# A change to a kernel

A Trainium2 kernel in raw Bass. Each change is traced through the code before it is run; then its result is given, and at the end why.

## The inputs

From the reference program:

~~~python
D_MODEL = 1024
BATCH = 1
SEQ = 256
DEPTH = 2
N_META = 16
Q_BLOCK = 128
ROPE_THETA = 500000.0
RMS_EPS = 1e-6
MLA_HEADS = 8
MLA_NOPE = 64
MLA_ROPE = 32
MLA_V = 64
MLA_Q_RANK = 384
MLA_KV_RANK = 256
DIFF_HEADS = 4
DIFF_DH = 64
DIFF_ROPE = DIFF_DH // 4
D_FF = -(-(8 * D_MODEL) // (3 * 256)) * 256
COL_Q_LAT = MLA_Q_RANK
COL_KV_LAT = MLA_KV_RANK
COL_K_ROPE = MLA_ROPE
COL_DIFF_Q = DIFF_HEADS * 2 * DIFF_DH
COL_DIFF_K = DIFF_HEADS * 2 * DIFF_DH
COL_DIFF_V = DIFF_HEADS * 2 * DIFF_DH
COL_GATE_A = D_MODEL
COL_GATE_B = D_MODEL
IN_COLS = COL_Q_LAT + COL_KV_LAT + COL_K_ROPE + COL_DIFF_Q + COL_DIFF_K + COL_DIFF_V + COL_GATE_A + COL_GATE_B
kernel_name = "hybrid_mla_diffattn_gated_block"
_drawn_inputs = setup_inputs
def setup_inputs(seed: int = 0) -> dict:
    key = jax.random.key(seed)
    ks = jax.random.split(key, 20)
    f32 = jnp.float32
    def w(k, shape, fan_in):
        return jax.random.normal(k, shape, f32) * (fan_in ** -0.5)
    def gain(k, shape):
        return 1.0 + 0.02 * jax.random.normal(k, shape, f32)
    return {
        "x": jax.random.normal(ks[0], (BATCH, SEQ, D_MODEL), f32),
        "meta_tokens": jax.random.normal(ks[1], (N_META, D_MODEL), f32),
        "norm_mix_pre": gain(ks[2], (DEPTH, D_MODEL)),
        "norm_mix_post": gain(ks[3], (DEPTH, D_MODEL)),
        "norm_ffn_pre": gain(ks[4], (DEPTH, D_MODEL)),
        "norm_ffn_post": gain(ks[5], (DEPTH, D_MODEL)),
        "w_in": w(ks[6], (DEPTH, D_MODEL, IN_COLS), D_MODEL),
        "mla_q_norm": gain(ks[7], (DEPTH, MLA_Q_RANK)),
        "mla_kv_norm": gain(ks[8], (DEPTH, MLA_KV_RANK)),
        "mla_w_uq": w(ks[9], (DEPTH, MLA_Q_RANK, MLA_HEADS * (MLA_NOPE + MLA_ROPE)), MLA_Q_RANK),
        "mla_w_ukv": w(ks[10], (DEPTH, MLA_KV_RANK, MLA_HEADS * (MLA_NOPE + MLA_V)), MLA_KV_RANK),
        "w_o_mla": w(ks[11], (DEPTH, MLA_HEADS * MLA_V, D_MODEL), MLA_HEADS * MLA_V),
        "diff_lambda": 0.1 * jax.random.normal(ks[12], (DEPTH, 4, DIFF_DH), f32),
        "diff_subln": gain(ks[13], (DEPTH, 2 * DIFF_DH)),
        "w_o_diff": w(ks[14], (DEPTH, DIFF_HEADS * 2 * DIFF_DH, D_MODEL), DIFF_HEADS * 2 * DIFF_DH),
        "w_out": w(ks[15], (DEPTH, D_MODEL, D_MODEL), D_MODEL),
        "w_gate_up": w(ks[16], (DEPTH, D_MODEL, 2 * D_FF), D_MODEL),
        "w_down": w(ks[17], (DEPTH, D_FF, D_MODEL), D_FF),
    }
def setup_inputs(seed=0):
    import zlib
    import numpy as np
    out = dict(_drawn_inputs(seed))
    spreads = {}
    factors = {'norm_ffn_post': 3.379,
     'mla_q_norm': 8.0,
     'mla_kv_norm': 7.302,
     'diff_lambda': 8.0,
     'diff_subln': 7.788}
    for name, (base, spread) in spreads.items():
        noise = np.random.default_rng([zlib.crc32(name.encode()), seed]).standard_normal(out[name].shape)
        drawn = base * np.exp(spread * noise) if base else spread * noise
        out[name] = __import__('jax').numpy.asarray(drawn.astype(out[name].dtype))
    for name, factor in factors.items():
        out[name] = (out[name] * factor).astype(out[name].dtype)
    return out
~~~

## The kernel

This version passes the check below. Parts that the changes do not touch are left out, as marked.

~~~python
import concourse.bass as bass
from concourse import mybir
from contextlib import ExitStack
import math
import numpy as np
P = 128
D_MODEL, SEQ, DEPTH, N_META = 1024, 256, 2, 16
TOK = SEQ + N_META
MLA_HEADS, NOPE, ROPE, MLA_V = 8, 64, 32, 64
Q_RANK, KV_RANK = 384, 256
DIFF_HEADS, DIFF_DH = 4, 64
DIFF_ROPE = DIFF_DH // 4
D_FF = -(-(8 * D_MODEL) // (3 * 256)) * 256
THETA, EPS = 500000.0, 1e-6
MLA_SCALE = 1.0 / math.sqrt(NOPE + ROPE)
DIFF_SCALE = 1.0 / math.sqrt(DIFF_DH)
LAM_INIT = [0.8 - 0.6 * math.exp(-0.3 * l) for l in range(DEPTH)]
MASKED = -1e30
KC = D_MODEL // P
QC, KVC = Q_RANK // P, KV_RANK // P
FC = D_FF // P
HW = NOPE + ROPE
# ... lines 23 to 26 left out
RING, RAW, AHEAD, BANKS = 8, 4, 6, 4
EXTRA = 2
# ... lines 29 to 38 left out
def first_map(u):
    return 2 * u if u < DIFF_HEADS else u + DIFF_HEADS
def token_chunks(t0):
# ... lines 42 to 48 stand in the diff
        "gate": [1] * 16, "oa": [2] * 4, "ob": [2] * 4, "out": [1] * 8, "gu": [1] * (2 * FC),
        "down": [0, 0, 0, 1] * KC}
TURNS = [("uq", 0), ("dv", 0), ("uq", 1), ("dv", 1), ("uq", 2), ("dv", 2), ("ukv", 0), ("dv", 3), ("ukv", 1)]
# ... lines 52 to 55 left out
G_MIXPRE, G_MIXPOST, G_FFNPRE, G_FFNPOST, G_Q, G_KV, G_SUB = 0, 8, 16, 24, 32, 35, 37
GAINS = 38
GAIN_COLS = 80
FIRST = 4
# ... lines 60 to 64 left out
class Plan:
    def __init__(self):
        self.slot, self.tile, self.name_of = {}, {}, []
        self.slot_done, self.tile_done = [], []
        done = 0
        for l in range(DEPTH):
            order = [(n, i) for n in ("lat", "dq", "dk") for i in range(len(ends_of(l, n)))] + TURNS
            order += [(n, i) for n in ("gate", "oa", "ob", "out", "gu", "down") for i in range(len(ends_of(l, n)))]
            for name, i in order:
                self.slot[l, name, i] = len(self.slot_done)
                for _ in range(ends_of(l, name)[i]):
                    done += 1
                    self.tile[l, name, sum(self.name_of[t] == (l, name) for t in range(len(self.name_of)))] = len(self.tile_done)
                    self.name_of.append((l, name))
                    self.tile_done.append(done)
                if ends_of(l, name)[i] == 0:
# ... lines 81 to 86 stand in the diff
            i = t - self.tile[l, name, 0]
            if name == "gu":
                b = i if i < BANKS + EXTRA else i % BANKS
# ... lines 90 to 95 left out
        self.sq0, self.add0, self.sq_place, self.sq_free = {}, {}, {}, {}
        s = a = 0
        users = []
        for l in range(DEPTH):
            for k in range(NORMS):
                if k in CHUNKS and (l or k != PRE_MIX):
# ... lines 102 to 108 stand in the diff
                        users.append(("sum", K) if last else ("add", a))
                    s += CHUNKS[k]
def build_trunk(nc: bass.Bass, xT, x_rows, first_weights, weights, lam_in, consts, gain_rows, out):
    f32, f32r, bf16 = mybir.dt.float32, mybir.dt.float32r, mybir.dt.bfloat16
    ALU, ACT, AX = mybir.AluOpType, mybir.ActivationFunctionType, mybir.AxisListType
    plan = Plan()
    ctx = ExitStack()
    with ctx:
        base = -(-nc.sbuf_base // 32) * 32
# ... lines 118 to 124 left out
        (w_raw, w_hi, w_lo, x_sb, hh, hl, y, rstd_h, rstd_q, acc, sq, rc_d, rs_d, rc_q, rs_q,
         cst, identb, maskb, small, lat, tres), at = place(base, [
            ("w_raw", [P, RAW, SLOT], f32), ("w_hi", [P, RING, SLOT], f32r), ("w_lo", [P, RING, SLOT], f32r),
            ("x_sb", [P, GAIN_COLS + KC * TOK], f32), ("h_hi", [P, KC, TOK], f32r), ("h_lo", [P, KC, TOK], f32r),
            ("y", [P, KC, TOK], f32),
            ("rstd_h", [P, TOK], f32), ("rstd_q", [P, TOK], f32), ("acc", [P, 2, TOK], f32), ("sq", [P, 2, TOK], f32),
# ... lines 131 to 137 stand in the diff
        gain = x_sb[:, 0:DEPTH * GAINS].rearrange("p (l g) -> p l g", l=DEPTH)
        rstd_kv = tres
        att0 = at
        (q_t, dqk, v_tok, gates), at = place(att0, [
            ("q_t", [P, MLA_HEADS, TOK], f32), ("dqk_t", [P, 8, TOK], f32),
            ("v_tok", [P, 3, 1024], f32), ("gates", [P, 16, TOK], f32)])
# ... lines 144 to 155 left out
        (pm,), _ = place(lat_tmp_at, [("pm", [16, 3, 256], f32)])
        (maskmb,), _ = place(gates_last_at, [("maskmb", [16, 256], bf16)])
        rot = {"dq": b_t, "dk": gates[:, 8:12, :], "uq": gates[:, 6:8, :]}
        q_rot = gates[:, 4:6, :]
# ... lines 160 to 173 left out
        cos_d, sin_d, cos_m, sin_m = (cst[:, P + TOK * i:P + TOK * (i + 1)] for i in range(4))
# ... lines 175 to 180 left out
        rec = [small[:, 32 + 12 * i:44 + 12 * i] for i in range(2)]
        mx = [small[:, 56 + 4 * i:60 + 4 * i] for i in range(2)]
        sm = [small[:, 64 + 4 * i:68 + 4 * i] for i in range(2)]
        mxm = small[0:16, 72:88]
        lamp = small[:, 92:96]
# ... lines 186 to 191 stand in the diff
        lam_raw = gates.rearrange("p a b -> p (a b)")[:, 12 * TOK:12 * TOK + 4 * DEPTH * DIFF_DH]
        ps = [ctx.enter_context(nc.psum_tensor(f"bank{i}", [P, 512], f32)) for i in range(8)]
        def sem(name):
            return ctx.enter_context(nc.semaphore(name))
        piece_in = [sem(f"piece_in{q}") for q in range(len(PIECES))]
        rows_in, row_squared = sem("rows_in"), sem("row_squared")
        piece_hi, piece_lo = sem("piece_hi"), sem("piece_lo")
        raw_in = [sem(f"raw_in{i}") for i in range(RAW)]
# ... lines 200 to 206 stand in the diff
        norm_sum, norm_std, norm_rec, norm_bc, norm_ready = (sem(n) for n in ("norm_sum", "norm_std", "norm_rec", "norm_bc", "norm_ready"))
        r_ready, h_hi, h_lo = sem("r_ready"), sem("h_hi_ready"), sem("h_lo_ready")
        lat_ready_hi, lat_ready_lo = sem("lat_hi_ready"), sem("lat_lo_ready")
        rope_in, rope_done, kr_ready = sem("rope_in"), sem("rope_done"), sem("kr_ready")
        k_copied, q_placed = sem("k_copied"), sem("q_placed")
        v_ready, v_copied = sem("v_ready"), sem("v_copied")
        v_padded, probs_padded = sem("v_padded"), sem("probs_padded")
        meta_half, meta_scores, meta_shift, meta_exp = (sem(n) for n in ("meta_half", "meta_scores", "meta_shift", "meta_exp"))
        meta_probs, meta_pt, meta_copied = sem("meta_probs"), sem("meta_pt"), sem("meta_copied")
        scores_ready, negmax_ready, exp_ready, probs_ready = (sem(n) for n in ("scores_ready", "negmax_ready", "exp_ready", "probs_ready"))
        pt_ready, pt_copied, pv_ready, out_hi, out_copied = (sem(n) for n in ("pt_ready", "pt_copied", "pv_ready", "out_hi", "out_copied"))
        od_squared, od_ready, od_hi_ready, od_lo_ready = sem("od_squared"), sem("od_ready"), sem("od_hi_ready"), sem("od_lo_ready")
        sig_ready, mix_ready, mix_hi, mix_lo = sem("sig_ready"), sem("mix_ready"), sem("mix_hi"), sem("mix_lo")
        gain_rows_in, r_turned, r_tok_ready = sem("gain_rows_in"), sem("r_turned"), sem("r_tok_ready")
        o_done, o_summed, o_biased, o_rooted, o_scaled, o_inverse, o_ready = (
            sem(n) for n in ("o_done", "o_summed", "o_biased", "o_rooted", "o_scaled", "o_inverse", "o_ready"))
        silu_done, ff_prod, ff_hi_ready, ff_lo_ready = sem("silu_done"), sem("ff_prod"), sem("ff_hi_ready"), sem("ff_lo_ready")
        block = ctx.enter_context(nc.Block())
        def piece_of(w, a, b):
# ... lines 226 to 231 stand in the diff
            return N_META if b >= 2 * DEPTH - 1 else 0
        @block.sync
        def _(sp):
            def load(n, width, i=None, per=0):
# ... lines 236 to 238 left out
                src = weights[bass.ds(m * P, P), 0:width] if i is not None else weights[m * P:(m + 1) * P, 0:width]
# ... lines 240 to 280 left out
        def _(act):
# ... lines 282 to 343 left out
            for l in range(DEPTH):
                t0, K0 = T0(l), NORMS * l
                S = lambda name, i=0: plan.slot[l, name, i]
                TL = lambda name, i=0: plan.tile[l, name, i]
# ... lines 348 to 351 left out
                for i in range(6):
                    split(S("lat") + i + HI_AHEAD)
# ... lines 354 to 360 stand in the diff
                                   scale=gain[:, l, G_Q + i:G_Q + i + 1]).then_inc(lat_ready_hi, 1)
                    if i < QC:
# ... lines 363 to 369 left out
                act.wait_ge(rope_done, 4 * l + 1)
                act.activation(k_t[64:96, :, :], krope[64:96, None, :].to_broadcast([32, MLA_HEADS, TOK]), ACT.Copy).then_inc(kr_ready, 1)
                for n in range(S("dq") + 4, S("dk") + 4):
# ... lines 373 to 385 stand in the diff
                    if g == 0:
                        act.wait_ge(v_padded, l + 1)
                    for c, (a, b) in enumerate(KEYS):
                        n = b - a
                        if g == 0:
                            act.activation(v_tok[0:n, c, 0:512], ps[4 + c][0:n, :], ACT.Copy).then_inc(v_copied, 1)
                        else:
# ... lines 393 to 402 stand in the diff
                def hi_out(u):
                    if u < DIFF_HEADS:
# ... lines 405 to 409 left out
                def pt_evac(u):
                    act.wait_ge(pt_ready, UNITS * l + u + 1)
                    b = u % 2
                    act.activation(pt[:, b, :], ps[6][:, 0:PT_COLS], ACT.Copy).then_inc(pt_copied, 1)
                for i in range(16):
                    u = i - 4
                    if u < 0:
# ... lines 417 to 428 stand in the diff
                    if u >= 1:
                        hi_out(u - 1)
# ... lines 431 to 439 left out
                        act.wait_ge(out_copied, UNITS * l + 4)
                        act.activation(b_t[:, :, t0:], od[:, :, t0:], ACT.Square).then_inc(od_squared, 1)
# ... lines 442 to 448 stand in the diff
                for i in range(2, 4):
                    split(S("oa") + i + HI_AHEAD)
                    for d in range(2 * i - 4, 2 * i - 2):
                        act.wait_ge(od_ready, DIFF_HEADS * l + d + 1)
                        act.activation(od_hi[:, d, t0:], od[:, d, t0:], ACT.Copy, scale=gsub[:, l:l + 1]).then_inc(od_hi_ready, 1)
                def square_tile(K, t, m):
# ... lines 455 to 461 stand in the diff
                        square(K, m, ps[bank_of(t)][:, t0:TOK], t0)
                def mix_split(m):
                    act.wait_ge(mix_ready, KC * l + m + 1)
                    act.activation(hh[:, m, t0:], gates[:, 8 + m, t0:], ACT.Copy).then_inc(mix_hi, 1)
# ... lines 466 to 475 left out
                def pair(j, i=None, first=False):
                    s, t = S("gu") + 2 * j, TL("gu") + 2 * j
                    per = 0 if i is None else RING
                    o = 0 if i is None else per * i
                    p = 0 if i is None else 4 * i
                    J = FC * l + j
# ... lines 482 to 488 stand in the diff
                    split(s + 1 + HI_AHEAD, i, per)
                def hi_ff(j, i=None):
# ... lines 491 to 493 left out
                    src = pbuf[:, j % 2, t0:] if i is None else pbuf[:, j % 2:j % 2 + 1, t0:]
# ... lines 495 to 518 left out
            for c in range(2):
# ... lines 520 to 524 left out
                act.wait_ge(o_biased, c + 1)
                act.activation(o_std[:, c:c + 1], o_sum[:, 2 * c + 1:2 * c + 2], ACT.Sqrt, bias=o_bias[:, c:c + 1], scale=1.0 / D_MODEL).then_inc(o_rooted, 1)
# ... lines 527 to 533 stand in the diff
                    pool.tensor_tensor(acc[:, K % 2, t0:], acc[:, K % 2, t0:], sq[:, plan.sq_place[K, c], t0:], ALU.add).then_inc(sq_added, 1)
            def rope_add(l, i, dst, src):
                if i == 0:
                    pool.wait_ge(sq_added, plan.add0[NORMS * l + NKV] + KVC - 1)
                else:
                    pool.wait_ge(rope_done, 4 * l + i)
# ... lines 540 to 548 left out
            for l in range(DEPTH):
# ... lines 550 to 552 left out
                rope_add(l, 0, krope[64:96, :], b_t[64:96, 0, :])
                pool.wait_ge(rope_done, 4 * l + 1)
# ... lines 555 to 569 stand in the diff
                def product(j, i=None):
                    o = 0 if i is None else RING * i
# ... lines 572 to 578 stand in the diff
                product(0)
                product(1)
# ... lines 581 to 587 left out
        def _(dve):
            steps = [0]
            def step(ins):
                steps[0] += 1
                ins.then_inc(dve_step, 1)
                return steps[0]
            def after(v):
                dve.wait_ge(dve_step, v)
# ... lines 596 to 608 left out
            def take(K, bank, dst, t0):
                dve.wait_ge(norm_bc, K + 1)
                dve.tensor_copy(dst[:, t0:], ps[bank][:, 64 + t0:64 + TOK]).then_inc(norm_ready, 1)
            def evac(t, dst, factor, rows=slice(0, P), t0=0):
                dve.wait_ge(pe_done, plan.tile_done[t])
                dve.tensor_tensor(dst, ps[bank_of(t)][rows, t0:TOK], factor, ALU.mult).then_inc(tile_free, 1)
            def lo_part(b, c, g, l, t0):
                dve.wait_ge(h_hi, KC * b + c + 1)
                dve.scalar_tensor_tensor(out=hl[:, c, t0:], in0=r[:, c, t0:], scalar=gain[:, l, g + c:g + c + 1],
# ... lines 618 to 641 stand in the diff
            dve.memset(eps, EPS).then_inc(const_ready, 1)
            dve.memset(ones, 1.0)
# ... lines 644 to 662 left out
            recip(PRE_MIX, 0)
# ... lines 664 to 670 stand in the diff
                dve.reduce_sum(lamp, prod, AX.X).then_inc(lam_ready, 1)
# ... lines 672 to 680 left out
            for l in range(DEPTH):
                t0, K0 = T0(l), NORMS * l
                S = lambda name, i=0: plan.slot[l, name, i]
                TL = lambda name, i=0: plan.tile[l, name, i]
# ... lines 685 to 695 left out
                for i in range(5):
                    c0 = t0 if i < QC else 0
                    if i >= 2 or l:
                        K = K0 + NQ if i < QC else K0 + NKV
# ... lines 700 to 714 left out
                dve.wait_ge(pe_done, plan.tile_done[t])
# ... lines 716 to 723 stand in the diff
                    if st == "dq":
                        dve.wait_ge(rope_done, 4 * l + 1)
                    for i in range(4):
                        split(S(st) + i + AHEAD)
                        t = TL(st) + i
                        dve.wait_ge(pe_done, plan.tile_done[t])
                        v = step(dve.tensor_tensor(b[:, i, c0:], ps[bank_of(t)][:, c0:TOK], rs_d[:, c0:], ALU.mult))
# ... lines 731 to 745 stand in the diff
                    if st != "ukv":
                        split(S(st, i) + AHEAD)
                    if st == "dv":
# ... lines 749 to 772 stand in the diff
                    return [(4, 0, 0), (5, 1, 2)] if u < DIFF_HEADS else [(4 + u % 2, u % 2, 0)]
                def negmax(u):
# ... lines 775 to 787 stand in the diff
                    e = unit_maps(u)[0][1]
# ... lines 789 to 792 left out
                    ins = dve.tensor_scalar(e_t[:, e, A0:A1], e_t[:, e, A0:A1], s[:, 1:2], None, ALU.mult)
# ... lines 794 to 852 left out
                K = K0 + NDIFF
# ... lines 854 to 941 left out
            for c in range(2):
# ... lines 943 to 952 left out
                for cols in halves:
                    dve.scalar_tensor_tensor(out=o_tok[:, c, cols], in0=o_tok[:, c, cols], scalar=o_rec[:, c:c + 1], in1=r_tok[:, c, cols],
                                             op0=ALU.mult, op1=ALU.add).then_inc(o_ready, 1)
        @block.tensor
        def _(pe):
            def slot_ready(n, i=None):
# ... lines 959 to 967 stand in the diff
                pe.matmul(dst, wh, hi, start=first, stop=False)
                pe.matmul(dst, wh, lo, start=False, stop=False)
                return pe.matmul(dst, wl, hi, start=False, stop=last)
            def tile(t, n, at, width, src, t0, i=None, per=0, inside=None):
                bank_free(t, i, per)
                for k, (a, b) in enumerate(src):
                    if inside and k in inside:
# ... lines 975 to 1001 stand in the diff
                        pe.wait_ge(h_hi, k + 1)
# ... lines 1003 to 1027 left out
            def sums(a, bank, col, srcs, count=True, last_ready=None):
                chunks = token_chunks(a)
                for s, src in enumerate(srcs):
                    if s:
                        last_ready()
                    for c, (t_a, _) in enumerate(chunks):
                        last = s == len(srcs) - 1 and c == len(chunks) - 1
                        mm = pe.matmul(ps[bank][:, col + c:col + c + 1], src[:, t_a:t_a + P], ones, start=s == 0 and c == 0, stop=last)
                if count:
# ... lines 1037 to 1053 stand in the diff
            def post_norm(K):
                norm_sums(K, 7, t0)
# ... lines 1056 to 1058 left out
            def norm_spread(K, bank, t0):
                pe.wait_ge(norm_rec, K + 1)
                spread(K, bank, t0)
            pe.wait_ge(warm_ready, 1)
            keep_clock(40)
            for l in range(DEPTH):
                t0, K0 = T0(l), NORMS * l
                S = lambda name, i=0: plan.slot[l, name, i]
                TL = lambda name, i=0: plan.tile[l, name, i]
                full = [(hh[:, k, :], hl[:, k, :]) for k in range(KC)]
                late = [(hh[:, k, t0:], hl[:, k, t0:]) for k in range(KC)]
                if l == 0:
# ... lines 1071 to 1084 stand in the diff
                        tile(TL(st) + i, S(st) + i, 0, P, src, c0, inside={6: latent_spreads} if (st, i) == ("dk", 3) else None)
                        if st == "dq" and i == 3:
# ... lines 1087 to 1091 left out
                for st, i in TURNS:
# ... lines 1093 to 1095 left out
                        tile(TL("dv", i), n, 0, P, full, 0)
                    elif st == "uq":
                        for j in (2 * i, 2 * i + 1):
                            tile(TL("uq", j), n, (j % 2) * QC * P, P, qsrc, t0)
                    else:
                        for h in range(4 * i, 4 * i + 4):
                            tile(TL("ukv", h), n, (h % 4) * KVC * P, P, kvsrc, 0)
# ... lines 1103 to 1111 stand in the diff
                            if g == 0:
                                mm = pe.transpose(ps[4 + c][0:b - a, s * P:(s + 1) * P], dv_t[:, s, a:b], ident)
                            else:
                                mm = pe.transpose(ps[4 + c][0:b - a, s * MLA_V:(s + 1) * MLA_V], kv_t[NOPE:, 4 * (g - 1) + s, a:b], ident[NOPE:, NOPE:])
                    mm.then_inc(v_ready, 1)
# ... lines 1117 to 1196 left out
                    tile(TL("gate") + i, S("gate") + i, 0, P, late, t0, inside=inside)
# ... lines 1198 to 1206 left out
                K = K0 + NDIFF
# ... lines 1208 to 1232 left out
                two_half_tiles("ob", src, lambda k: pe.wait_ge(od_lo_ready, DIFF_HEADS * l + k + 1))
# ... lines 1234 to 1236 left out
                    tile(TL("ob") + m, S("ob") + m // 2, (m % 2) * 4 * P, P, src, t0)
                first_tiles([(TL("out") + q, S("out") + q, late, t0) for q in range(2)], (mix_hi, mix_lo, KC * l))
                for m in range(2, KC):
                    slot_ready(S("out") + m)
# ... lines 1241 to 1251 stand in the diff
                        tile(gt + j, g0 + j, 0, P, late, t0, i=i, per=RING)
                if l == DEPTH - 1:
# ... lines 1254 to 1274 left out
            d0, g_last = S("down"), TL("gu") + 2 * FC
            def part(k, c, n):
                at, n0 = N_META + P * c, (d0 + k) % RING
                x_hi, x_lo = ff_hi[:, k, at:at + P], ff_lo[:, k, at:at + P]
                wh, wl = (w[:, n0, n * HALF:(n + 1) * HALF] for w in (w_hi, w_lo))
                dst = ps[2 * c + n][:, :]
# ... lines 1281 to 1287 stand in the diff
                for c in range(2):
                    for n in range(2):
                        mm = part(k, c, n)
                mm.then_inc(pe_done, 1)
# ... lines 1292 to 1323 left out
    plan = Plan()
# ... lines 1325 to 1334 left out
        S = lambda name, i=0: plan.slot[l, name, i]
# ... lines 1336 to 1338 left out
        for st, o in (("dq", O_DQ), ("dk", O_DK), ("dv", O_DV)):
# ... lines 1340 to 1391 left out
    ins = [nc.dram_tensor(k, v.shape, f32, kind="ExternalInput").ap() for k, v in arrays.items()]
# ... lines 1393 to 1396 left out
~~~

## The check

Each version is built for the chip and then run in the instruction-level simulator with its race detector on. The run must end, and the outputs must be finite and agree with the reference within bounds. A version can fail by a data race, a semaphore race, a deadlock, NaN or inf, wrong values, a read of memory that it has not written, or a refusal by the build. The simulator fills memory that was never written with NaN and refuses most reads of bytes that still belong to an earlier tile.

## Change 1, to the kernel above

~~~diff
--- before.py
+++ after.py
@@ -42,7 +42,7 @@
     return [c for c in CH if c[0] >= t0]
 NORMS = 7
 PRE_MIX, NQ, NKV, NDIFF, POST_MIX, PRE_FFN, POST_FFN = range(NORMS)
-PE_ADDS = {PRE_MIX, POST_MIX, PRE_FFN, POST_FFN}
+PE_ADDS = {POST_MIX, POST_FFN, NORMS + POST_MIX, NORMS + POST_FFN}
 LAST_NORM = NORMS * DEPTH - 1
 CHUNKS = {PRE_MIX: KC, NQ: QC, NKV: KVC, POST_MIX: KC, PRE_FFN: KC, POST_FFN: KC}
 ENDS = {"lat": [1] * 6, "dq": [1] * 4, "dk": [1] * 4, "dv": [1] * 4, "uq": [2, 2, 2], "ukv": [4, 4],
@@ -81,6 +81,11 @@
                     done += 1
                 self.slot_done.append(done)
         self.slots = len(self.slot_done)
+        self.emptied, counts = [], {}
+        for t, (l, name) in enumerate(self.name_of):
+            by = "act" if name == "uq" and t - self.tile[l, name, 0] >= 2 else "dve"
+            counts[by] = counts.get(by, 0) + 1
+            self.emptied.append((by, counts[by]))
         self.bank, self.before = [], []
         last = {}
         for t, (l, name) in enumerate(self.name_of):
@@ -102,7 +107,7 @@
                     K = l * NORMS + k
                     self.sq0[K], self.add0[K] = s, a
                     for c in range(1, CHUNKS[k]):
-                        last = c == CHUNKS[k] - 1 and k in PE_ADDS
+                        last = c == CHUNKS[k] - 1 and K in PE_ADDS
                         a += not last
                         self.sq_place[K, c] = len(users) % 2
                         self.sq_free[K, c] = users[-2] if len(users) >= 2 else None
@@ -131,7 +136,7 @@
             ("rcos_d", [P, TOK], f32), ("rsin_d", [P, TOK], f32), ("rcos_q", [P, TOK], f32),
             ("rsin_q", [P, TOK], f32),
             ("cst", [P, C_ALL - 512 + 128], f32), ("identb", [P, P], bf16), ("maskb", [P, P], bf16),
-            ("small", [P, 96], f32), ("lat", [P, 2, TOK], f32),
+            ("small", [P, 104], f32), ("lat", [P, 2, TOK], f32),
             ("tres", [P, TOK], f32)])
         lat_tmp_at = at - 4 * 3 * TOK
         r = x_sb[:, GAIN_COLS:].rearrange("p (k t) -> p k t", k=KC)
@@ -186,6 +191,7 @@
         idle = small[:, 90:91]
         idle_act = small[:, 91:92]
         gsub = small[:, 88:90]
+        pscale, nscale = small[:, 96:99], small[:, 99:101]
         o_sum = small[:, 8:12]
         x_sum = small[:, 56:59]
         o_bias, o_std, o_rec = small[:, 12:14], small[:, 14:16], small[:, 16:18]
@@ -200,7 +206,7 @@
         x_in = [sem(f"x_in{q}") for q in range(4)]
         id_in, tables_in, mask_in, lam_loaded, out_done = (sem(n) for n in ("id_in", "tables_in", "mask_in", "lam_loaded", "out_done"))
         hi_ready, lo_ready = sem("hi_ready"), sem("lo_ready")
-        pe_done, tile_free = sem("pe_done"), sem("tile_free")
+        pe_done, tile_free, act_free = sem("pe_done"), sem("tile_free"), sem("act_free")
         dve_step = sem("dve_step")
         warm_ready, const_ready, lam_ready, lam_exp = sem("warm_ready"), sem("const_ready"), sem("lam_ready"), sem("lam_exp")
         sq_ready, sq_added = sem("sq_ready"), sem("sq_added")
@@ -226,6 +232,9 @@
             return w[:, FIRST * P * a:FIRST * P * b].rearrange("p (s c) -> p s c", s=FIRST)
         def bank_of(t):
             return plan.bank[t]
+        def emptied(engine, t, more=0):
+            by, count = plan.emptied[t]
+            engine.wait_ge(act_free if by == "act" else tile_free, count + more)
         def T0(l):
             return 0 if l < DEPTH - 1 else N_META
         def boundary_from(b):
@@ -354,7 +363,7 @@
                     if i == 5:
                         continue
                     c0 = t0 if i < QC else 0
-                    act.wait_ge(tile_free, TL("lat") + i + 1)
+                    emptied(act, TL("lat") + i)
                     if l and i == 0:
                         act.wait_ge(pt_ready, UNITS * l)
                     act.activation(lat_hi[:, i, c0:], lat[:, i % 2, c0:], ACT.Copy,
@@ -373,13 +382,15 @@
                     split(n + HI_AHEAD)
                 for st, i in TURNS:
                     split(S(st, i) + HI_AHEAD)
-                    if (st, i) == ("dv", 2):
-                        act.wait_ge(rope_done, 4 * (l + 1))
-                        for q in range(4):
-                            act.activation(q_t[64:96, q::4, t0:], q_rot[32 * q:32 * q + 32, :, t0:], ACT.Copy).then_inc(q_placed, 1)
+                    if st == "uq" and i >= 1:
+                        for j in (2 * i, 2 * i + 1):
+                            t, h = TL("uq", j), 2 * j - 4
+                            act.wait_ge(pe_done, plan.tile_done[t])
+                            act.activation(q_t[0:NOPE, h, t0:], ps[bank_of(t)][0:NOPE, t0:TOK], ACT.Copy)
+                            act.activation(q_t[0:NOPE, h + 1, t0:], ps[bank_of(t)][NOPE:, t0:TOK], ACT.Copy).then_inc(act_free, 1)
                     if st == "ukv":
                         for h in range(4 * i, 4 * i + 4):
-                            act.wait_ge(tile_free, TL("ukv", h) + 1)
+                            emptied(act, TL("ukv", h))
                             act.activation(k_t[0:64, h, :], kv_t[0:64, h, :], ACT.Copy).then_inc(k_copied, 1)
                 def v_evac(g):
                     act.wait_ge(v_ready, 3 * l + g + 1)
@@ -393,10 +404,10 @@
                             act.activation(v_tok[0:n, c, 512 + 256 * (g - 1):768 + 256 * (g - 1)], ps[4 + c][0:n, 0:256], ACT.Copy).then_inc(v_copied, 1)
                 def exps(u):
                     maps = [(4, 0, 0), (5, 1, 2)] if u < DIFF_HEADS else [(4 + u % 2, u % 2, 0)]
-                    scale = DIFF_SCALE if u < DIFF_HEADS else MLA_SCALE
                     for m, (bank, e, s) in enumerate(maps):
                         act.wait_ge(negmax_ready, MAPS * l + first_map(u) + m + 1)
                         for part, (a, b) in enumerate(((B0, B1), (A0, A1))):
+                            scale = DIFF_SCALE if u < DIFF_HEADS else pscale[:, part:part + 1]
                             last = act.activation(e_t[:, e, a:b], ps[bank][:, a:b], ACT.Exp, bias=mx[u % 2][:, s + part:s + part + 1],
                                                   scale=scale, accum_out=sm[u % 2][:, s + part:s + part + 1])
                         last.then_inc(exp_ready, 1)
@@ -417,12 +428,16 @@
                         split(S("gate") + i + HI_AHEAD)
                         if i < 3:
                             v_evac(i)
+                            if i == 1:
+                                act.wait_ge(rope_done, 4 * (l + 1))
+                                for q in range(4):
+                                    act.activation(q_t[64:96, q::4, t0:], q_rot[32 * q:32 * q + 32, :, t0:], ACT.Copy).then_inc(q_placed, 1)
                             if i == 1 and l == 0:
                                 act.wait_ge(lam_ready, 1)
                                 act.activation(lam_e, lamp, ACT.Exp).then_inc(lam_exp, 1)
                         elif l == 0:
                             act.wait_ge(meta_shift, 1)
-                            act.activation(pm[:, 1, 0:128], pm[:, 0, 0:128], ACT.Exp, scale=MLA_SCALE)
+                            act.activation(pm[:, 1, 0:128], pm[:, 0, 0:128], ACT.Exp, scale=pscale[0:16, 2:3])
                             act.activation(pm[:, 1, 128:256], pm[:, 0, 128:256], ACT.Exp, scale=DIFF_SCALE).then_inc(meta_exp, 1)
                         continue
                     exps(u)
@@ -442,7 +457,7 @@
                 root(K0 + NDIFF, 6, 2 * DIFF_DH, t0, DIFF_HEADS, HEAD_SUMS)
                 hi_out(UNITS - 1)
                 for q in range(4):
-                    act.wait_ge(tile_free, TL("gate") + 4 * q + 4)
+                    emptied(act, TL("gate") + 4 * q + 3)
                     act.activation(gates[:, 4 * q:4 * q + 4, t0:], gates[:, 4 * q:4 * q + 4, t0:], ACT.Sigmoid).then_inc(sig_ready, 1)
                     if q % 2:
                         split(S("oa") + q // 2 + HI_AHEAD)
@@ -455,7 +470,7 @@
                     if m == KC - 2:
                         act.activation(idle_act, eps, ACT.Sqrt)
                     if m < KC - 1:
-                        act.wait_ge(tile_free, t + 1)
+                        emptied(act, t)
                         square(K, m, y[:, m, t0:], t0)
                     else:
                         act.wait_ge(pe_done, plan.tile_done[t])
@@ -482,7 +497,7 @@
                     split(s + HI_AHEAD, i, per)
                     if not first:
                         hi_ff(j - 1, i)
-                    act.wait_ge(tile_free, t + 1 + o)
+                    emptied(act, t, o)
                     if J >= 2:
                         act.wait_ge(ff_prod, J - 1 + p)
                     act.activation(sbuf_[:, j % 2, t0:], gbuf[:, j % 2, t0:], ACT.Silu).then_inc(silu_done, 1)
@@ -527,7 +542,7 @@
         @block.gpsimd
         def _(pool):
             def sum_squares(K, t0):
-                for c in range(1, CHUNKS[K % NORMS] - (K % NORMS in PE_ADDS)):
+                for c in range(1, CHUNKS[K % NORMS] - (K in PE_ADDS)):
                     pool.wait_ge(sq_ready, plan.sq0[K] + c + 1)
                     if c > 1:
                         pool.wait_ge(sq_added, plan.add0[K] + c - 1)
@@ -555,15 +570,15 @@
                 pool.memset(v_tok[:, 2, :], 0.0).then_inc(v_padded, 1)
                 pool.wait_ge(v_padded, l + 1)
                 rope_add(l, 1, dqk[:, 0:4, t0:], rot["dq"][:, :, t0:])
+                pool.wait_ge(pe_done, plan.tile_done[plan.tile[l, "ukv", MLA_HEADS - 1]])
                 rope_add(l, 2, dqk[:, 4:8, :], rot["dk"])
                 rope_add(l, 3, q_rot[:, :, t0:], rot["uq"][:, :, t0:])
                 pool.wait_ge(rope_done, 4 * (l + 1))
-                pool.wait_ge(pe_done, plan.tile_done[plan.tile[l, "ukv", MLA_HEADS - 1]])
                 if l == 0:
                     pool.memset(ptm[:, :, :], 0.0)
                 pool.memset(e_t[:, :, A1:E_COLS], 0.0).then_inc(probs_padded, 1)
                 for m in range(KC):
-                    pool.wait_ge(tile_free, plan.tile[l, "ob", m] + 1)
+                    emptied(pool, plan.tile[l, "ob", m])
                     pool.tensor_tensor(gates[:, 8 + m, t0:], gates[:, 8 + m, t0:], gates[:, m, t0:], ALU.add).then_inc(mix_ready, 1)
                 sum_squares(K0 + POST_MIX, t0)
                 sum_squares(K0 + PRE_FFN, t0)
@@ -572,7 +587,7 @@
                     p = 0 if i is None else 4 * i
                     J = FC * l + j
                     pool.wait_ge(silu_done, J + 1 + p)
-                    pool.wait_ge(tile_free, plan.tile[l, "gu", 0] + 2 * j + 2 + o)
+                    emptied(pool, plan.tile[l, "gu", 0] + 2 * j + 1, o)
                     if J >= 2:
                         pool.wait_ge(ff_lo_ready, J - 1 + p)
                     pool.tensor_tensor(pbuf[:, j % 2, t0:], sbuf_[:, j % 2, t0:], ubuf[:, j % 2, t0:], ALU.mult).then_inc(ff_prod, 1)
@@ -618,24 +633,31 @@
                                          in1=hh[:, c, t0:].bitcast(f32), op0=ALU.mult, op1=ALU.subtract).then_inc(h_lo, 1)
             def residual(b, K, gp, lp, t0):
                 parts, made = (tres, rstd_q), {}
-                for c in range(KC + 2):
-                    if c < KC:
-                        if c >= 2:
-                            dve.wait_ge(r_ready, KC * (b - 1) + c - 1)
-                        ins = dve.scalar_tensor_tensor(out=parts[c % 2][:, t0:], in0=y[:, c, t0:], scalar=gain[:, lp, gp + c:gp + c + 1],
-                                                       in1=ps[7][:, 64 + t0:64 + TOK], op0=ALU.mult, op1=ALU.mult)
-                        if c < KC - 1:
-                            made[c] = step(ins)
-                        else:
-                            ins.then_inc(norm_ready, 1)
-                    if 1 <= c <= KC:
-                        if c < KC:
-                            after(made[c - 1])
-                        else:
-                            dve.wait_ge(norm_ready, K + 1)
-                        dve.tensor_tensor(r[:, c - 1, t0:], r[:, c - 1, t0:], parts[(c - 1) % 2][:, t0:], ALU.add).then_inc(r_ready, 1)
+                def product(c):
                     if c >= 2:
-                        lo_part(b, c - 2, *nxt(b), t0)
+                        dve.wait_ge(r_ready, KC * (b - 1) + c - 1)
+                    ins = dve.scalar_tensor_tensor(out=parts[c % 2][:, t0:], in0=y[:, c, t0:], scalar=gain[:, lp, gp + c:gp + c + 1],
+                                                   in1=ps[7][:, 64 + t0:64 + TOK], op0=ALU.mult, op1=ALU.mult)
+                    if c < KC - 1:
+                        made[c] = step(ins)
+                    else:
+                        ins.then_inc(norm_ready, 1)
+                def add(c):
+                    if c < KC - 1:
+                        after(made[c])
+                    else:
+                        dve.wait_ge(norm_ready, K + 1)
+                    dve.tensor_tensor(r[:, c, t0:], r[:, c, t0:], parts[c % 2][:, t0:], ALU.add).then_inc(r_ready, 1)
+                product(0)
+                add(0)
+                product(1)
+                add(1)
+                for c in range(2, KC):
+                    product(c)
+                    lo_part(b, c - 2, *nxt(b), t0)
+                    add(c)
+                lo_part(b, KC - 2, *nxt(b), t0)
+                lo_part(b, KC - 1, *nxt(b), t0)
             def nxt(b):
                 return (G_FFNPRE, b // 2) if b % 2 else (G_MIXPRE, b // 2)
             dve.memset(x_sum, 0.0)
@@ -664,7 +686,7 @@
             take(PRE_MIX, 7, rstd_h, 0)
             def lambda_sums():
                 dve.wait_ge(lam_loaded, 16)
-                dve.wait_ge(tile_free, plan.tile[0, "ukv", MLA_HEADS - 1] + 1)
+                emptied(dve, plan.tile[0, "ukv", MLA_HEADS - 1])
                 pairs = lam_raw.rearrange("p (a two d) -> p a two d", a=2 * DEPTH, two=2)
                 prod = tres[:, 0:256].rearrange("p (a d) -> p a d", a=2 * DEPTH)
                 after(step(dve.tensor_tensor(prod, pairs[:, :, 0, :], pairs[:, :, 1, :], ALU.mult)))
@@ -716,8 +738,17 @@
                 v = step(dve.tensor_tensor(b_t[64:96, 0, :], ps[bank_of(t)][64:96, 0:TOK], rs_q[64:96, :], ALU.mult))
                 evac(t, krope[64:96, :], rc_q[64:96, :], rows=slice(64, 96))
                 after(v)
-                dve.wait_ge(tile_free, t + 1)
+                emptied(dve, t)
                 dve.stream_shuffle(b_t[64:96, 0, :], b_t[64:96, 0, :], swap_m).then_inc(rope_in, 1)
+                def query_scales(K, n):
+                    dve.wait_ge(norm_rec, K + 1)
+                    col = rec[K % 2]
+                    step(dve.tensor_scalar(pscale[:, 0:1], col[:, n - 1:n], MLA_SCALE, None, ALU.mult))
+                    v = step(dve.tensor_scalar(pscale[:, 1:2], col[:, n - 2:n - 1], MLA_SCALE, None, ALU.mult))
+                    if n == 3:
+                        dve.tensor_scalar(pscale[:, 2:3], col[:, 0:1], MLA_SCALE, None, ALU.mult)
+                    after(v)
+                    dve.tensor_scalar(nscale, pscale[:, 0:2], -1.0, None, ALU.mult).then_inc(norm_ready, 1)
                 for st, base_c in (("dq", 0), ("dk", 4)):
                     c0 = t0 if st == "dq" else 0
                     b = rot[st]
@@ -731,15 +762,13 @@
                         evac(t, dqk[:, base_c + i, c0:], rc_d[:, c0:], t0=c0)
                         if st == "dq" and i == 3:
                             recip(K0 + NQ, t0)
+                            query_scales(K0 + NQ, len(token_chunks(t0)))
                             recip(K0 + NKV, 0)
                         if st == "dk" and i == 3:
-                            take(K0 + NQ, 7, rstd_q, t0)
                             take(K0 + NKV, 6, rstd_kv, 0)
                             dve.wait_ge(norm_ready, K0 + NKV + 1)
-                            v = step(dve.tensor_tensor(rc_q[:, t0:], rstd_q[:, t0:], cos_m[:, t0:], ALU.mult))
-                            v = step(dve.tensor_tensor(rs_q[:, t0:], rstd_q[:, t0:], sin_m[:, t0:], ALU.mult))
                     after(v)
-                    dve.wait_ge(tile_free, TL(st) + 4)
+                    emptied(dve, TL(st) + 3)
                     dve.stream_shuffle(b[:, :, c0:], b[:, :, c0:], swap_d).then_inc(rope_in, 1)
                 dve.wait_ge(kr_ready, l + 1)
                 for st, i in TURNS:
@@ -749,24 +778,19 @@
                         evac(TL("dv", i), dv_t[:, i, :], rstd_h[:, :])
                         if i == 0:
                             after(products)
-                            dve.wait_ge(tile_free, TL("uq", 1) + 1)
+                            emptied(dve, TL("uq", 1))
                             dve.stream_shuffle(rot["uq"][:, :, t0:], rot["uq"][:, :, t0:], swap_m).then_inc(rope_in, 1)
                     elif st == "ukv":
                         for h in range(4 * i, 4 * i + 4):
                             evac(TL("ukv", h), kv_t[:, h, :], rstd_kv[:, :])
                             if h == 4 * i:
                                 split(S(st, i) + AHEAD)
-                    else:
-                        for j in (2 * i, 2 * i + 1):
+                    elif i == 0:
+                        for j in range(2):
                             t = TL("uq", j)
                             dve.wait_ge(pe_done, plan.tile_done[t])
-                            if j < 2:
-                                products = step(dve.tensor_tensor(rot["uq"][:, j, t0:], ps[bank_of(t)][:, t0:TOK], rs_q[:, t0:], ALU.mult))
-                                evac(t, q_rot[:, j, t0:], rc_q[:, t0:], t0=t0)
-                            else:
-                                h = 2 * j - 4
-                                dve.tensor_tensor(q_t[0:NOPE, h, t0:], ps[bank_of(t)][0:NOPE, t0:TOK], rstd_q[0:NOPE, t0:], ALU.mult)
-                                evac(t, q_t[0:NOPE, h + 1, t0:], rstd_q[NOPE:, t0:], rows=slice(NOPE, P), t0=t0)
+                            products = step(dve.tensor_tensor(rot["uq"][:, j, t0:], ps[bank_of(t)][:, t0:TOK], sin_m[:, t0:], ALU.mult))
+                            evac(t, q_rot[:, j, t0:], cos_m[:, t0:], t0=t0)
                 def gate(i):
                     evac(TL("gate") + i, gates[:, i, t0:], rstd_h[:, t0:], t0=t0)
                 def unit_maps(u):
@@ -775,13 +799,15 @@
                     U = UNITS * l + u
                     if U >= 2:
                         dve.wait_ge(probs_ready, U - 1)
-                    scale = DIFF_SCALE if u < DIFF_HEADS else MLA_SCALE
                     for m, (bank, e, s) in enumerate(unit_maps(u)):
                         dve.wait_ge(scores_ready, MAPS * l + first_map(u) + m + 1)
                         dve.reduce_max(mx[u % 2][:, s:s + 1], ps[bank][:, B0:B1], AX.X)
                         v = step(dve.reduce_max(mx[u % 2][:, s + 1:s + 2], ps[bank][:, A0:A1], AX.X))
                         after(v)
-                        dve.tensor_scalar(mx[u % 2][:, s:s + 2], mx[u % 2][:, s:s + 2], -scale, None, ALU.mult).then_inc(negmax_ready, 1)
+                        if u < DIFF_HEADS:
+                            dve.tensor_scalar(mx[u % 2][:, s:s + 2], mx[u % 2][:, s:s + 2], -DIFF_SCALE, None, ALU.mult).then_inc(negmax_ready, 1)
+                        else:
+                            dve.tensor_tensor(mx[u % 2][:, s:s + 2], mx[u % 2][:, s:s + 2], nscale, ALU.mult).then_inc(negmax_ready, 1)
                 def probs(u):
                     M = MAPS * l + first_map(u)
                     s = sm[u % 2]
@@ -959,9 +985,9 @@
                 pe.wait_ge(lo_ready, n + 1 + (0 if i is None else RING * i))
             def bank_free(t, i=None, per=0):
                 if i is not None:
-                    pe.wait_ge(tile_free, t - BANKS + 1 + per * i)
+                    emptied(pe, t - BANKS, per * i)
                 elif plan.before[t] is not None:
-                    pe.wait_ge(tile_free, plan.before[t] + 1)
+                    emptied(pe, plan.before[t])
             def block(t, n, at, width, hi, lo, t0, first, last, ahead=0):
                 dst = ps[bank_of(t + ahead)][0:width, t0:TOK]
                 wh, wl = (w[:, n % RING, at:at + width] for w in (w_hi, w_lo))
@@ -975,27 +1001,27 @@
                         inside[k]()
                     mm = block(t, n, at + k * width, width, a, b, t0, k == 0, k == len(src) - 1, ahead=0 if i is None else per)
                 mm.then_inc(pe_done, 1)
-            def first_tiles(tiles, ready, before=None, spread_factors=None):
+            def first_tiles(tiles, ready):
                 if tiles[0][1]:
                     slot_ready(tiles[-1][1])
                 bank_free(max((t for t, *_ in tiles), key=lambda t: -1 if plan.before[t] is None else plan.before[t]))
                 hi_sem, lo_sem, base = ready
-                for k in range(KC):
-                    if before and k in before:
-                        before[k]()
-                    pe.wait_ge(hi_sem, base + k + 1)
-                    for j, (t, n, src, t0) in enumerate(tiles):
-                        if spread_factors and k == KC - 1 and j == 2:
-                            spread_factors()
-                        for q, w in enumerate((w_hi, w_lo)):
-                            pe.matmul(ps[bank_of(t)][:, t0:TOK], w[:, n % RING, k * P:(k + 1) * P], src[k][0],
-                                      start=k == 0 and q == 0, stop=False)
+                def low(k):
                     pe.wait_ge(lo_sem, base + k + 1)
                     for t, n, src, t0 in tiles:
                         mm = pe.matmul(ps[bank_of(t)][:, t0:TOK], w_hi[:, n % RING, k * P:(k + 1) * P], src[k][1],
                                        start=False, stop=k == KC - 1)
                         if k == KC - 1:
                             mm.then_inc(pe_done, 1)
+                for k in range(KC):
+                    pe.wait_ge(hi_sem, base + k + 1)
+                    for t, n, src, t0 in tiles:
+                        for q, w in enumerate((w_hi, w_lo)):
+                            pe.matmul(ps[bank_of(t)][:, t0:TOK], w[:, n % RING, k * P:(k + 1) * P], src[k][0],
+                                      start=k == 0 and q == 0, stop=False)
+                    if k:
+                        low(k - 1)
+                low(KC - 1)
             def start_tiles(src):
                 for i, (a, b) in enumerate(PIECES):
                     for k in range(a, b):
@@ -1037,17 +1063,17 @@
                     mm.then_inc(norm_sum, 1)
             def norm_sums(K, bank, t0):
                 k = K % NORMS
-                pe.wait_ge(sq_added, plan.add0[K] + CHUNKS[k] - 1 - (k in PE_ADDS))
+                pe.wait_ge(sq_added, plan.add0[K] + CHUNKS[k] - 1 - (K in PE_ADDS))
                 before = K - 1 if k == NKV else K
                 if before > 0:
                     pe.wait_ge(norm_ready, before)
-                parts = [acc[:, K % 2, :]] + ([sq[:, plan.sq_place[K, CHUNKS[k] - 1], :]] if k in PE_ADDS else [])
+                parts = [acc[:, K % 2, :]] + ([sq[:, plan.sq_place[K, CHUNKS[k] - 1], :]] if K in PE_ADDS else [])
                 sums(t0, bank, 0, parts, last_ready=lambda: pe.wait_ge(sq_ready, plan.sq0[K] + CHUNKS[k]))
             def spread(K, bank, t0, col=0, count=True):
                 for c, (a, _) in enumerate(token_chunks(t0)):
                     mm = pe.transpose(ps[bank][:, 64 + a:64 + a + P], rec[K % 2][:, col + c:col + c + 1].to_broadcast([P, P]), ident)
                 if count:
-                    mm.then_inc(norm_bc, 1)
+                    mm.then_inc(norm_bc, int(count))
             def keep_clock(n):
                 for _ in range(n):
                     pe.matmul(ps[6][:, 0:P], identb[:, :], identb[:, :], start=True, stop=True)
@@ -1071,14 +1097,14 @@
                     start_tiles(full)
                 else:
                     first_tiles([(TL("lat") + q, S("lat") + q, *((late, t0) if q < QC else (full, 0))) for q in range(BANKS)],
-                                (h_hi, h_lo, KC * 2 * l), {KC - 1: lambda: norm_sums(K0 + PRE_MIX, 7, 0)},
-                                lambda: norm_spread(K0 + PRE_MIX, 7, 0))
+                                (h_hi, h_lo, KC * 2 * l))
+                first_norm = {4: first_spread} if l == 0 else {0: lambda: norm_sums(K0 + PRE_MIX, 7, 0), 4: lambda: norm_spread(K0 + PRE_MIX, 7, 0)}
                 for i in range(4, 6):
                     slot_ready(S("lat") + i)
-                    tile(TL("lat") + i, S("lat") + i, 0, P if i < 5 else HW, full, 0, inside={4: first_spread} if (l, i) == (0, 5) else None)
+                    tile(TL("lat") + i, S("lat") + i, 0, P if i < 5 else HW, full, 0, inside=first_norm if i == (4 if l else 5) else None)
                 def latent_spreads():
-                    norm_spread(K0 + NQ, 7, t0)
-                    norm_spread(K0 + NKV, 6, 0)
+                    pe.wait_ge(norm_rec, K0 + NKV + 1)
+                    spread(K0 + NKV, 6, 0, count=2)
                 for st, src, c0 in (("dq", late, t0), ("dk", full, 0)):
                     for i in range(4):
                         slot_ready(S(st) + i)
@@ -1103,9 +1129,11 @@
                 def v_transposes(g):
                     if g == 0:
                         pe.wait_ge(norm_ready, K0 + NKV + 1)
-                        pe.wait_ge(tile_free, TL("dv", 3) + 1)
+                        emptied(pe, TL("dv", 3))
+                        for b in range(BANKS, BANKS + EXTRA):
+                            emptied(pe, max(t for t in range(TL("gate")) if plan.bank[t] == b))
                     else:
-                        pe.wait_ge(tile_free, TL("ukv", 4 * g - 1) + 1)
+                        emptied(pe, TL("ukv", 4 * g - 1))
                         pe.wait_ge(v_copied, 9 * l + 3 * g)
                     for c, (a, b) in enumerate(KEYS):
                         for s in range(4):
@@ -1241,11 +1269,10 @@
                     tile(TL("out") + m, S("out") + m, 0, P, late, t0)
                 post_norm(K0 + POST_MIX)
                 g0, gt = S("gu"), TL("gu")
-                first_tiles([(gt + q, g0 + q, late, t0) for q in range(BANKS)], (h_hi, h_lo, KC * (2 * l + 1)),
-                            {KC - 1: lambda: norm_sums(K0 + PRE_FFN, 7, t0)}, lambda: norm_spread(K0 + PRE_FFN, 7, t0))
+                first_tiles([(gt + q, g0 + q, late, t0) for q in range(BANKS)], (h_hi, h_lo, KC * (2 * l + 1)))
                 for j in range(4, 4 + RING):
                     slot_ready(g0 + j)
-                    tile(gt + j, g0 + j, 0, P, late, t0)
+                    tile(gt + j, g0 + j, 0, P, late, t0, inside={0: lambda: norm_sums(K0 + PRE_FFN, 7, t0), 4: lambda: norm_spread(K0 + PRE_FFN, 7, t0)} if j == 4 else None)
                 with pe.Fori(1, 5) as i:
                     for j in range(4, 4 + RING):
                         slot_ready(g0 + j, i)
@@ -1281,7 +1308,7 @@
                 pe.matmul(dst, x_hi, wh, start=k == 0, stop=False)
                 pe.matmul(dst, x_hi, wl, start=False, stop=False)
                 return pe.matmul(dst, x_lo, wh, start=False, stop=k == FC - 1)
-            pe.wait_ge(tile_free, g_last)
+            emptied(pe, g_last - 1)
             for k in range(FC - TAIL):
                 slot_ready(d0 + k)
                 pe.wait_ge(ff_lo_ready, FC * (DEPTH - 1) + k + 1)
~~~

### Trace

**Step 1, the hunks.**
- `PE_ADDS` is keyed by K: {4, 6, 11, 13}. PRE_MIX and PRE_FFN leave it.
- `Plan.emptied` gives each tile (engine, count). `act_free` and `emptied()` replace the `tile_free` waits.
- `small` grows from 96 to 104 columns. `pscale` is 96:99 and `nscale` 99:101.
- ACT evacuates uq tiles 2..5 into `q_t`. The `q_placed` copies move to gate i == 1.
- `exps`, the meta exp and `negmax` use per-row scales.
- Pool's wait on the last ukv tile moves ahead of `rope_add(l, 2, ...)`.
- `residual` is reordered.
- `query_scales` replaces `take(K0 + NQ)` and the rc_q/rs_q products. One spread carries `count=2`.
- `first_tiles` delays each low part by one k. The norm sums and spreads move into lat 4 (l = 1) and gu 4.
- `v_transposes(0)` waits on banks 4 and 5.

**Step 2, the tile counters.** Does every count match its increments? Tiles are numbered in the order in which `emptied` counts them. In each layer uq tiles 2..5 go to `act`: counts 1..4 for l = 0 and 5..8 for l = 1. ACT increments `act_free` once per tile, on the second of its two copies. DVE keeps one `tile_free` per other tile, the last layer's `down` tiles apart. In the `TURNS` branch `elif i == 0` DVE empties uq 0 and 1 only, so dv 1 after uq 3 carries the next dve count. The loop form `emptied(pe, t - BANKS, per * i)` adds 8 per trip. All tiles there are gu, hence dve. `emptied(pe, g_last - 1)` equals the old bound less the eight ACT tiles. The counts that are waited for agree.

**Step 3, one wait for several banks.** `first_tiles` waits only for the latest predecessor. With two counters, could an ACT-emptied predecessor escape? Its callers are lat in layer 1, out and gu. The tiles just ahead of them are down, ob and out, many tiles after uq. The map for those groups is left out. Gate tiles wait for their own predecessors through `tile`. `v_transposes(0)` names the last tile of banks 4 and 5 explicitly, whichever engine empties it. No escape is visible.

**Step 4, uq evacuation on ACT.** For i = 1, j = 2 and 3, so h = 2j - 4 = 0 and 2. For i = 2, h = 4 and 6. With h + 1, all eight heads are filled. Each is an fp32 PSUM read and an SBUF write, legal for ScalarE. Each follows `act.wait_ge(pe_done, ...)`. Is `q_t` ordered before the MLA scores? `q_placed` is now incremented by ACT after these copies, and ScalarE's queue is strict FIFO. The PE wait on `q_placed` is left out.

**Step 5, the moved rope work.** Can Pool's earlier wait for ukv 7 form a cycle? ukv needs bank frees from DVE and ACT. ACT in `TURNS` no longer waits for `rope_done` 4(l + 1). Left in its old place at dv 2, that wait would have closed the cycle. DVE waits there for `kr_ready`, which depends on rope_done 4l + 1, before Pool's block. After ukv 7 Pool finishes ropes 2 and 3, then ACT copies at gate i == 1. `v_evac(1)` ahead of it needs v_ready 3l + 2, and `v_transposes(1)` needs ukv 3 emptied and v_copied 9l + 3. Neither visible wait involves `q_placed`. The DVE guard before gate tiles overwrite `gates[:, 4:12]` is not printed; it cannot be judged.

**Step 6, deferred query normalisation.** `q_t` and `q_rot` now lack rstd_q, so a score row is too large by 1/rstd_q of its query. The row is a partition, and `ACT.Exp` computes exp(scale * s + bias). The scale is `pscale[:, part]`, the bias max * `nscale`. The scale is positive, so the raw maximum remains the right one. Part 0 is B and takes col n - 1; part 1 is A and takes n - 2. With n = 3 the meta chunk is column 0, kept in `pscale[:, 2:3]` and sliced to rows 0:16. With n = 2, columns 1 and 0 are used. The sums place `src[:, t_a:t_a + P]` into column c, which fits this indexing.

**Step 7, ordering of the scale bytes.** The Trainium skill says a DVE read after a DVE write needs a wait. `after(v)` stands before `nscale`, and v follows column 0's step. `nscale` raises norm_ready to K0 + 2. DVE later waits for K0 + NKV + 1 = K0 + 3, so the later negmax read is covered. ACT reads behind `negmax_ready` or `meta_shift`, which DVE raises later. Columns 96:101 fit in 104 and miss `lamp` at 92:96. The growth is 32 bytes per partition.

**Step 8, norm_bc and norm_ready.** `spread(..., count=2)` raises norm_bc by 2 on the last transpose, restoring K0 + 3 for `take(K0 + NKV)`. The Trainium skill speaks of compute increments by 1. Is 2 a refusal? No printed rule of the builder rejects it, and the skill does not say that a larger one is illegal in encoding. This remains a risk. Bank 7 has no NQ spread left to protect. `rec[K % 2]` of NQ is read before norm_ready rises.

**Step 9, residual.** c = 2: `product(2)` waits r_ready 8(b - 1) + 1, raised by `add(0)`; lo 0 waits for h_hi, which ACT makes; `add(2)` waits for its step. Middle c = 5: `parts[1]` was read by `add(3)`, and the wait asks for four adds. c = 7: the product raises norm_ready and `add(7)` waits for it. Lo 6 and 7 follow. h_lo stays in order.

**Step 10, norms and first_tiles.** Order: hi 0, hi 1, low 0, ..., hi 7, low 6, low 7. The start flag is on k = 0, q = 0 only, one bank per tile, and stop and pe_done are in low 7. Pool now adds seven squares for PRE_FFN, `add0` counts seven, and `norm_sums` waits for add0 + 7 with one part.

Does putting sums behind lat 4 or gu 4 hang? The tile's bank must not await lat 0 or gu 0, which need rstd. For gu, `b = i if i < BANKS + EXTRA` gives bank 4. For lat the rule is left out. Layer 0 already runs lat 4 ahead of `first_spread`, so there it cannot reuse lat 0's bank. Slot +4 is within AHEAD = 6 of the last lo split. HI_AHEAD is left out, though lo parts need hi first. The sums at k = 0 precede the spread at k = 4, so the root and reciprocal can run between.

**Step 11, forecast.** No fault is established. The riskiest new access is ACT's read of uq banks followed by PE's reuse, closed by `.then_inc(act_free, 1)` and `emptied(pe, plan.before[t])`. What remains is the unseen guard on `gates`, the lat bank map, and the increment by 2. The version is expected to pass.

Verdict before the run: it passes the check (chance of passing: 84 in 100).

### Result

The version passed the check. It also gave the right result on a Trainium2 chip.

## Why change 1 passed

A near version deadlocked:

~~~text
DeadlockException: Deadlock detected!
simulate(): machine quiescent with 62 timeline(s) still parked — deadlock:
  core 0 I-1886: parked on SemWait { wait: SyncWait { sync_type: semaphore, id: 125, ant_name: Some("tile_free"), wait_mode: sem_ge_imm, wait_value: Some(53), wait_reg: None }, receive_overhead_ns: 35 }
  core 0 I-2382: parked on SemWait { wait: SyncWait { sync_type: semaphore, id: 125, ant_name: Some("tile_free"), wait_mode: sem_ge_imm, wait_value: Some(32), wait_reg: None }, receive_overhead_ns: 7 }
[cut]
~~~

From that version to this one:

~~~diff
--- before.py
+++ after.py
@@ -687,5 +687,5 @@
             def lambda_sums():
                 dve.wait_ge(lam_loaded, 16)
-                dve.wait_ge(tile_free, plan.tile[0, "ukv", MLA_HEADS - 1] + 1)
+                emptied(dve, plan.tile[0, "ukv", MLA_HEADS - 1])
                 pairs = lam_raw.rearrange("p (a two d) -> p a two d", a=2 * DEPTH, two=2)
                 prod = tres[:, 0:256].rearrange("p (a d) -> p a d", a=2 * DEPTH)
~~~

The change splits one counter in two, so every wait that used tile number plus one must be recounted. In layer 0, `lat`, `dq` and `dk` take tiles 0 to 13, and `TURNS` takes 14 to 31. The last `ukv` tile is 31. Four `uq` tiles before it (17, 18, 20, 21) now raise `act_free`, so `tile_free` stands at 28 once DVE has emptied tile 31.

The near version kept `plan.tile[0, "ukv", MLA_HEADS - 1] + 1`, which is 32. The message shows I-2382 parked on `tile_free` at 32, likely this wait. The four missing increments would come from the first four gate tiles. Those belong to DVE, the engine that is waiting, so likely it waits on its own later work; the call of `lambda_sums` is left out. ACT waits for `lam_ready` at gate 1. The other printed wait, 53, is the recounted number of `ob` tile 0 (tile 56 less 4, plus 1), likely Pool's `emptied(pool, plan.tile[l, "ob", m])`, and so a consequence.

`emptied(dve, plan.tile[0, "ukv", MLA_HEADS - 1])` asks for 28 and holds. The rule is from the code: a wait must count only the increments of its own semaphore. The chip run of the passing version was also right.

The trace in hindsight. The forecast was right. Step 2 decided it by recounting both counters, but it never named the wait in `lambda_sums`, the place that broke in the near version; its numbers there, 28 against 32, were not worked out.

Step 3 is false in "The map for those groups is left out": for gu the map is printed, `b = i if i < BANKS + EXTRA else i % BANKS`, as step 10 itself quotes.

Steps 3, 4, 5 and 10 rested partly on left-out lines: the lat bank map, the PE wait on `q_placed`, the guard on `gates` and `HI_AHEAD`. Step 7's claim that DVE raises `meta_shift` rested on one too. The pass settles these in the simulator, and the chip run gave the right result. It also shows that the build accepts the increment by 2 that step 8 left open.

To carry over. When some tiles' evacuations move to another engine with its own semaphore, recompute every wait on the old semaphore, one-off waits such as `lambda_sums` included, and compare each with the increments made before that point.
